# A change to a kernel

A Trainium2 kernel in raw Bass. Each change is traced through the code before it is run; then its result is given, and at the end why.

## The inputs

From the reference program:

~~~python
D_MODEL = 1024
BATCH = 1
SEQ = 128
DEPTH = 1
DEC_BATCH = 1
DEC_SEQ = 1024
PAST_LEN = 128
GRID_W = 64
NH = 4
DK = 128
DV = 256
D_A = NH * DV
CHUNK = 64
POOL_WINDOWS = (2, 4, 8, 16)
POOL_GROUP = 128
D_POOL = POOL_GROUP * len(POOL_WINDOWS)
D_FF = 2816
CONV_W = 3
EPS = 1e-6
IN_SIZES = (NH * DK, NH * DK, D_A, D_A, 2 * NH, 2 * NH, D_POOL, D_MODEL, D_MODEL)
IN_COLS = int(sum(IN_SIZES))
IN_SPLIT_POINTS = [int(s) for s in np.cumsum(IN_SIZES)[:-1]]
kernel_name = 'bidir_mlstm_pool_hybrid_diffusion_step'
_drawn_inputs = setup_inputs
def setup_inputs(seed: int = 0) -> dict:
    key = jax.random.key(seed)
    ks = jax.random.split(key, 32)
    nrm = lambda kk, shape, s: jax.random.normal(kk, shape, jnp.float32) * s
    gain = lambda kk, shape: 1.0 + 0.05 * jax.random.normal(kk, shape, jnp.float32)
    b_i = -1.0 + 0.1 * jax.random.normal(ks[10], (DEPTH, 2 * NH), jnp.float32)
    b_f = jnp.linspace(3.0, 6.0, 2 * NH, dtype=jnp.float32)[None, :] + 0.1 * jax.random.normal(ks[11], (DEPTH, 2 * NH), jnp.float32)
    return {
        'x_prompt': nrm(ks[0], (BATCH, SEQ, D_MODEL), 1.0),
        'x_sample': nrm(ks[1], (DEC_BATCH, DEC_SEQ, D_MODEL), 1.0),
        'state_C': nrm(ks[2], (DEC_BATCH, DEPTH, 2, NH, DK, DV), DK ** -0.5),
        'state_n': nrm(ks[3], (DEC_BATCH, DEPTH, 2, NH, DK), DK ** -0.5),
        'state_m': nrm(ks[4], (DEC_BATCH, DEPTH, 2, NH), 0.5),
        'c': nrm(ks[5], (DEC_BATCH, D_MODEL), 1.0),
        'c_ctx': nrm(ks[6], (D_MODEL,), 1.0),
        'w_ada': nrm(ks[7], (DEPTH, D_MODEL, 6 * D_MODEL), 0.5 * D_MODEL ** -0.5),
        'b_ada': nrm(ks[8], (DEPTH, 6 * D_MODEL), 0.02),
        'g_pre_mix': gain(ks[9], (DEPTH, D_MODEL)),
        'g_post_mix': gain(ks[12], (DEPTH, D_MODEL)),
        'g_pre_ffn': gain(ks[13], (DEPTH, D_MODEL)),
        'g_post_ffn': gain(ks[14], (DEPTH, D_MODEL)),
        'w_in': nrm(ks[15], (DEPTH, D_MODEL, IN_COLS), D_MODEL ** -0.5),
        'b_gates': jnp.concatenate([b_i, b_f], axis=-1),
        'g_head': gain(ks[16], (DEPTH, NH, DV)),
        'w_pool': nrm(ks[17], (DEPTH, len(POOL_WINDOWS), POOL_GROUP, POOL_GROUP), POOL_GROUP ** -0.5),
        'pool_scale': 1.0 + 0.1 * jax.random.normal(ks[18], (DEPTH, D_POOL), jnp.float32),
        'w_br_a': nrm(ks[19], (DEPTH, D_A, D_MODEL), D_A ** -0.5),
        'w_br_b': nrm(ks[20], (DEPTH, D_POOL, D_MODEL), D_POOL ** -0.5),
        'w_out': nrm(ks[21], (DEPTH, D_MODEL, D_MODEL), D_MODEL ** -0.5),
        'w_up': nrm(ks[22], (DEPTH, D_MODEL, 2 * D_FF), D_MODEL ** -0.5),
        'conv_w': nrm(ks[23], (DEPTH, CONV_W, 2 * D_FF), CONV_W ** -0.5),
        'conv_b': nrm(ks[24], (DEPTH, 2 * D_FF), 0.02),
        'w_down': nrm(ks[25], (DEPTH, D_FF, D_MODEL), D_FF ** -0.5),
    }
def setup_inputs(seed=0):
    import zlib
    import numpy as np
    out = dict(_drawn_inputs(seed))
    spreads = {}
    factors = {'state_C': 8.0,
     'state_n': 8.0,
     'state_m': 8.0,
     'g_post_mix': 3.6,
     'g_pre_ffn': 2.813,
     'g_post_ffn': 3.944,
     'g_head': 6.949,
     'conv_b': 7.567,
     'pool_scale': 2.842}
    for name, (base, spread) in spreads.items():
        noise = np.random.default_rng([zlib.crc32(name.encode()), seed]).standard_normal(out[name].shape)
        drawn = base * np.exp(spread * noise) if base else spread * noise
        out[name] = __import__('jax').numpy.asarray(drawn.astype(out[name].dtype))
    for name, factor in factors.items():
        out[name] = (out[name] * factor).astype(out[name].dtype)
    return out
~~~

## The kernel

This version passes the check below. Parts that the changes do not touch are left out, as marked.

~~~python
import numpy as np
import concourse.bass as bass
from concourse import mybir
F32 = mybir.dt.float32
F32R = mybir.dt.float32r
BF16 = mybir.dt.bfloat16
ALU = mybir.AluOpType
ACT = mybir.ActivationFunctionType
P = 128
DM = 1024
KD = DM // P
CTX = 128
LAT = 1024
T = CTX + LAT
NT = T // P
NB = 3
BW = T // NB
TB = BW // P
NH = 4
DK = 128
DV = 256
VW = DV + 1
# ... lines 23 to 32 left out
GR = 36
V_BADA, V_GPM, V_GQM, V_GPF, V_GQF, V_GH, V_PS, V_C = 0, 48, 56, 64, 72, 80, 88, 92
V_W0, V_W1, V_W2, V_CB = 108, 152, 196, 240
NV = 284
H_ID, H_SEL, H_MASK, H_POOL = 0, 128, 128 + 8 * 128, 128 + 10 * 128
# ... lines 38 to 74 left out
    return mains, seg_start
def build(nc, x_prompt, x_sample, state_C, state_n, state_m, c, c_ctx, w_ada, b_ada, g_pre_mix, g_post_mix,
          g_pre_ffn, g_post_ffn, w_in, b_gates, g_head, w_pool, pool_scale, w_br_a, w_br_b, w_out, w_up,
# ... lines 78 to 87 stand in the diff
    for s in range(1, NM):
        raw_items.append(("unit", s))
        if s <= 48 - ADA0:
# ... lines 91 to 98 left out
    use_of = {}
# ... lines 100 to 117 left out
    Q_P1 = 3 * len(uses)
    U_YA = len(uses)
# ... lines 120 to 128 left out
    base = [(nc.sbuf_base + 63) // 64 * 64]
    def place(name, shape, dt=F32, at=None):
        size = int(np.prod(shape[1:])) * (2 if dt == BF16 else 4)
        off = base[0] if at is None else at
        if at is None:
            base[0] += (size + 31) // 32 * 32
        return nc.alloc_sbuf_tensor_at(name, shape, dt, offset=off)
    ident = place("ident", [P, P])
    vT = place("vT", [P, NV])
# ... lines 138 to 143 left out
    stat = place("stat", [P, 4, NT])
# ... lines 145 to 147 left out
    H_hi = place("H_hi", [P, KD, T], F32R)
    H_lo = place("H_lo", [P, KD, T], F32R)
    ring_hi = place("ring_hi", [P, RS, 1024], F32R)
# ... lines 151 to 169 stand in the diff
    Wt = place("Wt", [P, 2, P])
    Et = place("Et", [P, 2, P])
    Pt = place("Pt", [P, 2, P])
    kw = place("kw", [P, 2, P])
    qs = place("qs", [P, 2, P])
    sel = place("sel", [P, 8, P], F32R)
    idbf = place("idbf", [P, P], BF16)
# ... lines 177 to 209 stand in the diff
    x1_dram = nc.dram_tensor("z_x1", (NT, P, DM), F32, kind="Internal").ap()
    S = lambda name: nc.alloc_semaphore(name)
    s_cst, s_vec, s_x, s_wg, s_st0 = S("s_cst"), S("s_vec"), S("s_x"), S("s_wg"), S("s_st0")
    landed = [S(f"landed{i}") for i in range(RS)]
    hi_ready, lo_ready, ada_used = S("hi_ready"), S("lo_ready"), S("ada_used")
    done0, evac0 = S("done0"), S("evac0")
    done1, evac1 = S("done1"), S("evac1")
    done2, evac2 = S("done2"), S("evac2")
    act_seq, dve_seq, pool_seq = S("act_seq"), S("dve_seq"), S("pool_seq")
    vec_done, cond_done, ada0_done, coef1 = S("vec_done"), S("cond_done"), S("ada0_done"), S("coef1")
    ss_done, rt_done, x_scaled = S("ss_done"), S("rt_done"), S("x_scaled")
    t_done, tl_done = S("t_done"), S("tl_done")
    g_lf, g_ready, g_pe, g_tok = S("g_lf"), S("g_ready"), S("g_pe"), S("g_tok")
    ones_done = S("ones_done")
    attB = S("attB")
    attA, attX, attP, attN, attC = S("attA"), S("attX"), S("attP"), S("attN"), S("attC")
# ... lines 226 to 232 stand in the diff
    coef2, gtb_pe, gtb_done = S("coef2"), S("gtb_pe"), S("gtb_done")
    x_in = [S("x_in0"), S("x_in1")]
    x1_ready, x1_stored = S("x1_ready"), [S("x1s0"), S("x1s1")]
# ... lines 236 to 242 stand in the diff
    s_outn = [S("s_outA"), S("s_outB")]
    def tile_cols(w, kt, c0):
        return w.rearrange("(k p) c -> p k c", p=P)[:, 0:kt, c0:c0 + P]
    cols_of = {"q": CQ, "k": CK, "v": CV, "o": CO, "u": CU, "ga": CGA, "gb": CGB}
    def unit_source(s):
# ... lines 248 to 259 stand in the diff
    def row_parts(b):
        return [(0, 1, CTX), (CTX, (BW - CTX) // ROW, ROW)] if b == 0 else [(0, BW // ROW, ROW)]
    def put_out(eng, t):
        eng.wait_ge(fin_o, t + 1)
        dst = y_prompt[0] if t == 0 else y_sample[0, (t - 1) * P:t * P, :]
        eng.dma_start(dst, acc[:, t, :]).then_inc(s_outn[t % 2], 16)
# ... lines 266 to 276 left out
    stage_no = {it: w for w, it in enumerate(stage_order())}
    def n_stage():
        return len(stage_no)
    NORM_AFTER = (4, 7, 8)
    def gate_rows(pe, coef, g0):
        pe.wait_ge(coef2, 1)
        for cond in range(2):
            if g0 + cond:
                pe.wait_ge(gtb_done, g0 + cond)
            for k in range(KD):
                mm = pe.matmul(ps[:, 6 + k // 4, (k % 4) * P:(k % 4 + 1) * P],
# ... lines 288 to 291 left out
    def evac_q(act, q0, dst, scale, exps, done, evac, ps_):
        for b in range(NB):
            act.wait_ge(done, q0 + b + 1)
            kw_ = {} if scale is None else {"scale": scale}
            act.activation(dst[:, b * BW:(b + 1) * BW], ps_[:, b, 0:BW], ACT.Copy, **kw_).then_inc(evac, 1)
            if b == 0:
                exps()
    def free_slot(eng, s):
        p = s - RS
        if p < 0:
# ... lines 302 to 317 stand in the diff
            for v in vecA:
                n = v.shape[0] // P
                sp.dma_start(vecs[at:at + n, 0, :], v.rearrange("(r p) -> r p", p=P)).then_inc(s_vec, 16)
                at += n
            for j, o, v in ((1, 0, conv_w[0, 0]), (1, 44, conv_w[0, 1]), (2, 0, conv_w[0, 2]), (2, 44, conv_b[0])):
                sp.dma_start(vecs[o:o + 44, j, :], v.rearrange("(r p) -> r p", p=P)).then_inc(s_vec, 16)
            sp.dma_start(X0[:, 0, :], x_prompt[0]).then_inc(s_x, 16)
            sp.dma_start(X0[:, 1:NT, :], x_sample[0].rearrange("(t p) d -> p t d", p=P)).then_inc(s_x, 16)
            for n, it in enumerate(raw_items):
# ... lines 327 to 332 left out
                if it[0] == "ada":
                    src, kt = tile_cols(w_ada[0], KD, it[1] * P), KD
                else:
                    src, kt = unit_source(it[1])
# ... lines 337 to 368 left out
        def _(pool):
# ... lines 370 to 376 left out
            for d in range(2):
                pool.dma_start(gbias[32 * d:32 * d + 4, 0:1], bg[4 * d:4 * d + 4, :]).then_inc(s_wg, 16)
                pool.dma_start(gbias[32 * d:32 * d + 4, 1:2], bg[8 + 4 * d:12 + 4 * d, :]).then_inc(s_wg, 16)
                pool.dma_start(m0t[32 * d:32 * d + 4, :], state_m[0, 0, d].rearrange("(r c) -> r c", c=1)).then_inc(s_wg, 16)
            pool.dma_start(wgate[:, :, :], w_in[0].rearrange("(k p) c -> p k c", p=P)[:, :, CG:CG + 16]).then_inc(s_wg, 16)
            pool.dma_start(poolM[:, :, :], consts[:, H_POOL:H_POOL + 8 * P].rearrange("p (m c) -> p m c", c=P)).then_inc(s_wg, 16)
# ... lines 383 to 390 stand in the diff
                for d in range(2):
                    pool.dma_start(Cst[:, d, 0:DV], state_C[0, 0, d, h]).then_inc(c_in, 16)
                    pool.dma_start(Cst[:, d, DV:VW], state_n[0, 0, d, h].rearrange("(r c) -> r c", c=1)).then_inc(c_in, 16)
                pool.wait_ge(attC, 18 * h + 2)
# ... lines 395 to 416 stand in the diff
                src = x_prompt[0] if t == 0 else x_sample[0, (t - 1) * P:t * P, :]
                pool.dma_start(xld[:, t % 2, :], src).then_inc(x_in[t % 2], 16)
                if t >= 1:
                    pool.wait_ge(x1_ready, t)
                    pool.dma_start(x1_dram[t - 1], X1[:, t - 1, :]).then_inc(x1_stored[(t - 1) % 2], 16)
            pool.wait_ge(x1_ready, NT)
            pool.dma_start(x1_dram[NT - 1], X1[:, NT - 1, :]).then_inc(x1_stored[(NT - 1) % 2], 16)
# ... lines 424 to 436 stand in the diff
                if q >= 3:
                    pe.wait_ge(evac0, q - 2)
            def mm3(out, whi, wlo, xhi, xlo, first, last):
# ... lines 440 to 442 left out
            def block_product(out, s, b, kt, xhi, xlo, pieces=None):
                r = s % RS
                for k in range(kt):
                    w = slice(k * P, (k + 1) * P)
                    tok = slice(b * BW, (b + 1) * BW)
                    mm = mm3(out, ring_hi[:, r, w], ring_lo[:, r, w], xhi[:, k, tok], xlo[:, k, tok], k == 0, k == kt - 1)
# ... lines 449 to 521 left out
            def hm_turn(h):
                pe.wait_ge(hscaled, h + 1)
                for j in range(2):
                    turn(None, lambda o, t, j=j: pe.transpose(o, hm[h % 2][:, t, j * P:(j + 1) * P], ident[:, :]),
                         3 * use_of[("hm", 2 * h + j)])
            for m, (kind, idx) in enumerate(mains):
# ... lines 528 to 558 left out
                if m and mains[m - 1][0] == "v":
                    vi = mains[m - 1][1]
                    pe.wait_ge(evac0, 3 * use_of[("main", m - 1)] + 3)
                    turn(None, lambda o, t: pe.transpose(o, sc[vi % 2][:, t * P:(t + 1) * P], ident[:, :]),
                         3 * use_of[("turn", vi)])
# ... lines 564 to 591 stand in the diff
                                 k == 0, k == KD - 1)
                    mm.then_inc(done0, 1)
            for d in range(KD):
                s = S_OUT + d
                pe.wait_ge(lo_ready, s + 1)
                for b in range(NB):
# ... lines 598 to 600 left out
                    for k in range(KD):
# ... lines 602 to 605 left out
                        mm = mm3(ps[:, b, 0:BW], ring_hi[:, r, w], ring_lo[:, r, w], H_hi[:, k, tok], H_lo[:, k, tok],
# ... lines 607 to 667 left out
        def _(act):
            seq = [0]
            def link(ins):
                seq[0] += 1
                ins.then_inc(act_seq, 1)
                act.wait_ge(act_seq, seq[0])
            def hi_split(s):
                if s >= S_FF:
                    return ff_hi(s - S_FF, None)
                n = raw_n(s)
                w = unit_width(s)
                act.wait_ge(landed[n % RS], 16 * (n // RS + 1))
                free_slot(act, s)
                act.activation(ring_hi[:, s % RS, 0:w], raw[:, n % RS, 0:w], ACT.Copy).then_inc(hi_ready, 1)
# ... lines 682 to 741 left out
            def evac_copy(q0, dst, scale=None, func=ACT.Copy):
                for b in range(NB):
                    act.wait_ge(done0, q0 + b + 1)
                    out = dst(b)
                    src = ps[:, b, 0:BW]
                    if len(out.shape) == 3:
                        src = src.rearrange("p (t s) -> p t s", s=P)
                    kw_ = {} if scale is None else {"scale": scale}
                    act.activation(out, src, func, **kw_).then_inc(evac0, 1)
            def hm_evac(h):
                for j in range(2):
                    item = ("hm", 2 * h + j)
                    st = stage_slot(item)
                    q0 = 3 * use_of[item]
                    evac_copy(q0, lambda b: stage[st][:, b * BW:(b + 1) * BW])
                    put(item, q0 + 3)
            def hm_norm(h):
                act.wait_ge(attN, 18 * (h + 1))
# ... lines 760 to 766 stand in the diff
            hi_split(1)
            for m, (kind, idx) in enumerate(mains):
                seg = m - SEG
# ... lines 770 to 773 left out
                if 1 <= m <= 48 - ADA0:
                    j = ADA0 + m - 1
                    act.wait_ge(ada_used, j + 1)
                    act.wait_ge(done0, q0 + 1)
                    act.activation(modT[:, j, :], ps[:, 0, 400:402], ACT.Identity, bias=vT[:, V_BADA + j:V_BADA + j + 1])
                if kind == "gates":
                    act.wait_ge(s_wg, 16 * 9)
# ... lines 781 to 792 stand in the diff
                    def exps():
                        h, i = seg // 9, seg % 9
                        e = h * 9 + i
# ... lines 796 to 822 left out
                if m and mains[m - 1][0] == "v":
                    vi = mains[m - 1][1]
                    q1 = 3 * use_of[("turn", vi)]
                    if vi == 0:
                        act.wait_ge(s_out, 32)
                    evac_copy(q1, lambda b: vaug[(vi // 2) % 2][:, b * TB:(b + 1) * TB, (vi % 2) * P:(vi % 2 + 1) * P])
                if m == 2:
                    act.wait_ge(g_pe, 1)
                    for src, dst, f, sc_ in ((3, a_tok, ACT.Copy, 1.0), (4, en_tok, ACT.Exp, -1.0)):
                        for d in range(2):
# ... lines 833 to 866 stand in the diff
                evac_copy(3 * (U_OUT + d), lambda b: yT[:, d, b * BW:(b + 1) * BW])
                if d == 0:
                    for cond in range(2):
                        act.wait_ge(gtb_pe, cond + 1)
                        act.activation(gtb1[:, cond, :], ps[:, 6:8, :].rearrange("p a b -> p (a b)"), ACT.Copy).then_inc(gtb_done, 1)
# ... lines 872 to 930 left out
        def _(dve):
            seq = [0]
            def link(ins):
                seq[0] += 1
                ins.then_inc(dve_seq, 1)
                dve.wait_ge(dve_seq, seq[0])
            def sub_hi(out, full, hi):
                return dve.tensor_tensor(out, full, hi.bitcast(F32), ALU.subtract)
            def lo_split(s):
                if s >= S_FF:
                    return ff_lo(s - S_FF, None)
                n, w = raw_n(s), unit_width(s)
                dve.wait_ge(hi_ready, s)
                sub_hi(ring_lo[:, s % RS, 0:w], raw[:, n % RS, 0:w], ring_hi[:, s % RS, 0:w]).then_inc(lo_ready, 1)
            def ff_lo(j, i):
                n0, r = N_FF + j, (S_FF + j) % RS
                dve.wait_ge(hi_ready, lin(S_FF + j, 12, i))
                sub_hi(ring_lo[:, r, :], raw[:, n0 % RS, :], ring_hi[:, r, :]).then_inc(lo_ready, 1)
            def rows(col, n):
# ... lines 950 to 956 stand in the diff
            dve.wait_ge(s_wg, 16 * 9)
            dve.memset(ring_hi[:, 0, :].bitcast(F32), 0.0)
            link(dve.memset(ring_lo[:, 0, :].bitcast(F32), 0.0))
# ... lines 960 to 974 left out
            def norm_lo(q0, n0, tile, b):
                for k in range(KD):
                    w = n0 + b * KD + k
                    dve.wait_ge(evac0, q0 + b * KD + k + 1)
                    tok = slice(b * BW, (b + 1) * BW)
                    sub_hi(H_lo[:, k, tok], tile[:, w % 2, :], H_hi[:, k, tok]).then_inc(tl_done, 1)
# ... lines 981 to 1002 stand in the diff
                dve.tensor_copy(mprev[bwd, 1:NT - 1], m3[bwd, 2:NT, 0])
                dve.tensor_tensor(aa, li, bb, ALU.subtract)
                link(dve.tensor_tensor(gg, bb, mm_, ALU.subtract))
                link(dve.tensor_tensor(yy.rearrange("p (t s) -> p t s", s=P), gg.rearrange("p (t s) -> p t s", s=P),
# ... lines 1007 to 1050 left out
            for m, (kind, idx) in enumerate(mains):
# ... lines 1052 to 1055 left out
                if m == SEG - 4:
                    dve.wait_ge(g_tok, 1)
                    dve.wait_ge(s_out, 32)
                    dve.memset(vaug[0][:, :, DV:VW], 1.0)
                    dve.memset(vaug[1][:, :, DV:VW], 1.0).then_inc(ones_done, 1)
                if seg >= 0:
                    h, i = seg // 9, seg % 9
# ... lines 1063 to 1068 stand in the diff
                        dve.wait_ge(hrt, 2 * h + 2)
                        link(dve.reciprocal(hstat[:, 0, :], hstat[:, 1, :]))
# ... lines 1071 to 1111 stand in the diff
                    dve.wait_ge(mixhi, b * KD + k + 1)
                    sub_hi(H_lo[:, k, tok], mixF[:, k, tok], H_hi[:, k, tok]).then_inc(mix_ready, 1)
            for d in range(KD):
# ... lines 1115 to 1119 left out
            for t in range(NT):
# ... lines 1121 to 1137 left out
                    scale_tile(t - 2)
                if t == NT - 1:
                    scale_tile(t - 1)
# ... lines 1141 to 1147 stand in the diff
                    ins.then_inc(dve_ff, 1)
                def settle():
                    dve.wait_ge(dve_ff, lin(n[0], 48, i))
                for half in range(2):
                    for j in splits[half]:
                        ff_lo(j, i)
                    tile = cv if half else cg
                    for b in range(NB):
                        dve.wait_ge(conv_a, lin(6 * f + 3 * half + b + 1, 24, i))
                        def tap(lo, nr, ln, shift):
                            out = tile[:, b * BW + lo:b * BW + lo + nr * ln].rearrange("p (r c) -> p r c", c=ln)
                            src = ps[:, b + 3 * half, lo:lo + nr * ln].rearrange("p (r c) -> p r c", c=ln)
                            if shift < 0:
                                out, src, w = out[:, :, 1:ln], src[:, :, 0:ln - 1], V_W0
                            else:
                                out, src, w = out[:, :, 0:ln - 1], src[:, :, 1:ln], V_W2
                            return dve.scalar_tensor_tensor(out=out, in0=src, scalar=vcol(w + NF * half + f, i), in1=out,
                                                            op0=ALU.mult, op1=ALU.add)
                        parts = row_parts(b)
                        for pt in parts:
                            step(tap(*pt, -1))
                        settle()
                        tok = slice(b * BW, (b + 1) * BW)
                        if half == 0:
                            for pt in parts:
                                ins = tap(*pt, 1)
                            ins.then_inc(conv_g, 1)
                        else:
                            for pt in parts:
                                step(tap(*pt, 1))
# ... lines 1178 to 1183 stand in the diff
            def add_halves(ch, t, i):
                for hb in range(2):
                    dve.wait_ge(done2, lin(NT + 18 * ch + 2 * t + hb + 1, 36, i))
                    cols = slice(hb * 512, (hb + 1) * 512)
                    dve.tensor_tensor(acc[:, t, cols], ps[:, 6 + hb, :], acc[:, t, cols], ALU.add).then_inc(evac2, 1)
            ff_up_dve(0, 0, 0, [[2], [3]], None)
            ff_up_dve(1, 1, 0, [[4], []], None)
            dve.wait_ge(acc_zero, 1)
            with dve.Fori(0, (NC - 1) // 2) as i:
# ... lines 1193 to 1212 stand in the diff
                if t:
                    finish(t - 1)
# ... lines 1215 to 1235 left out
~~~

## The check

Each version is built for the chip and then run in the instruction-level simulator with its race detector on. The run must end, and the outputs must be finite and agree with the reference within bounds. A version can fail by a data race, a semaphore race, a deadlock, NaN or inf, wrong values, a read of memory that it has not written, or a refusal by the build. The simulator fills memory that was never written with NaN and refuses most reads of bytes that still belong to an earlier tile.

## Change 1, to the kernel above

~~~diff
--- before.py
+++ after.py
@@ -78,10 +78,13 @@
           conv_w, conv_b, w_down, consts, y_prompt, y_sample, new_C, new_n, new_m):
     mains, SEG = plan()
     NM = len(mains)
+    SEG_P = SEG + NT * (NH - 1) + 3
     RS = 3
+    LS = 5
     ADA0 = 16
     S_BR = NM
-    S_OUT = S_BR + 16
+    S_YA = S_BR + 8
+    S_OUT = S_YA + 8
     S_FF = S_OUT + 8
     n_units = S_FF + 4 + 6 * (NC - 1) + 2
     raw_items = [("ada", a) for a in range(ADA0)]
@@ -151,19 +154,24 @@
     ring_lo = place("ring_lo", [P, RS, 1024], F32R)
     raw = place("raw", [P, RS, 1024])
     R = base[0]
-    QKVW = T + T + NT * VW
-    qT = [place(f"qT{i}", [P, T]) for i in range(2)]
-    kT = [place(f"kT{i}", [P, T]) for i in range(2)]
-    vaug = [place(f"vaug{i}", [P, NT, VW]) for i in range(2)]
+    qT, kT, vaug, hm = [None, None], [None, None], [None, None], [None, None]
+    for i in range(2):
+        base_of_head1 = base[0]
+        qT[i] = place(f"qT{i}", [P, T])
+        kT[i] = place(f"kT{i}", [P, T])
+        vaug[i] = place(f"vaug{i}", [P, NT, VW])
+        if i == 0:
+            SC0 = base[0]
+            sc = [place(f"sc{j}", [P, T]) for j in range(2)]
+        HM1 = base[0]
+        hm[i] = place(f"hm{i}", [P, NT, DV])
     stage = [place(f"stage{i}", [P, T]) for i in range(2)]
-    SC0 = base[0]
-    sc = [place(f"sc{i}", [P, T]) for i in range(2)]
-    HM0 = base[0]
-    hm = [place(f"hm{i}", [P, NT, DV]) for i in range(2)]
+    base_of_gates = base[0]
     GS = place("GS", [P, T], F32R)
     YS = place("YS", [P, T], F32R)
     a_tok = place("a_tok", [P, NT, 2, NH])
     en_tok = place("en_tok", [P, NT, 2, NH])
+    ST0 = base[0]
     Cst = place("Cst", [P, 2, VW])
     Cctx = place("Cctx", [P, 2, VW])
     AT0 = base[0]
@@ -177,33 +185,38 @@
     maskbf = place("maskbf", [P, 2, P], BF16)
     assert base[0] <= nc.sbuf_usable_end, (base[0], nc.sbuf_usable_end)
     X0 = place("X0", [P, NT, DM], at=R)
-    Gt = place("Gt", [P, 8, T], at=R)
-    vecs = place("vecs", [P, 3, P], at=AT0)
-    tsc = place("tsc", [P, 2, BW], at=SC0)
-    reset = place("reset", [P, T], at=HM0)
-    wgate = place("wgate", [P, KD, 16], at=HM0 + 4 * T)
-    gbias = place("gbias", [P, 2], at=HM0 + 4 * T + 512)
-    m0t = place("m0t", [P, 1], at=HM0 + 4 * T + 544)
-    mprev = place("mprev", [P, NT], at=HM0 + 4 * T + 576)
-    poolM = place("poolM", [P, 8, P], at=HM0 + 9216)
-    wpool = place("wpool", [P, 4, P], at=HM0 + 9216 + 4096)
+    Gt = [place(f"Gt{r}", [P, T], at=(R if r < 4 else base_of_head1) + (r % 4) * 4 * T) for r in range(8)]
+    vecs = place("vecs", [P, 3, P], at=AT0 + 2048)
+    tsc = place("tsc", [P, 2, BW], at=base_of_head1)
+    reset = place("reset", [P, T], at=ST0)
+    wgate = place("wgate", [P, KD, 16], at=ST0 + 4 * T)
+    gbias = place("gbias", [P, 2], at=ST0 + 4 * T + 512)
+    m0t = place("m0t", [P, 1], at=ST0 + 4 * T + 544)
+    mprev = place("mprev", [P, NT], at=ST0 + 4 * T + 576)
+    poolM = place("poolM", [P, 8, P], at=HM1)
+    mask32 = place("mask32", [P, 2 * P], at=HM1 + 6144)
+    wpool = place("wpool", [P, 4, P], at=HM1 + 4096)
     pT_hi = place("pT_hi", [P, 4, T], F32R, at=R)
-    pT_lo = place("pT_lo", [P, 4, T], F32R, at=R + 16 * T)
-    mixF = place("mixF", [P, KD, T], at=R + 32 * T)
-    ld = place("ld", [P, 4, T], at=R + 64 * T)
+    pF = place("pF", [P, 4, T], at=SC0)
+    pT_lo = place("pT_lo", [P, 4, T], F32R, at=SC0)
+    mixF = place("mixF", [P, KD, T], at=SC0 + 16 * T)
+    LD0 = base_of_gates
+    ld = place("ld", [P, LS, T], at=LD0)
+    assert SC0 + 16 * T == base_of_head1 and SC0 + 48 * T <= LD0 and LD0 + 4 * LS * T <= nc.sbuf_usable_end
     yT = place("yT", [P, KD, T], at=R)
-    X1 = place("X1", [P, NT, DM], at=R + 32 * T)
-    gtb1 = place("gtb1", [P, 2, DM], at=R + 64 * T)
-    xld = place("xld", [P, 2, DM], at=R + 64 * T + 8192)
-    tsc2 = place("tsc2", [P, 2, BW], at=R + 80 * T)
+    X1 = place("X1", [P, NT, DM], at=SC0 + 16 * T)
+    gtb1 = place("gtb1", [P, 2, DM], at=LD0)
+    xld = place("xld", [P, 2, DM], at=LD0 + 8192)
+    tsc2 = place("tsc2", [P, 2, BW], at=LD0 + 16 * T)
     acc = place("acc", [P, NT, DM], at=R)
-    fT_hi = place("fT_hi", [P, 2, 2, T], F32R, at=R + 32 * T)
-    fT_lo = place("fT_lo", [P, 2, 2, T], F32R, at=R + 48 * T)
-    cg = place("cg", [P, T], at=R + 64 * T)
-    cv = place("cv", [P, T], at=R + 68 * T)
-    x1ld = place("x1ld", [P, 2, DM], at=R + 64 * T)
-    gtb2 = place("gtb2", [P, 2, DM], at=R + 72 * T)
-    assert R + 72 * T + 8192 <= nc.sbuf_usable_end
+    FF0 = R + 4 * NT * DM
+    fT_hi = place("fT_hi", [P, 2, 2, T], F32R, at=FF0)
+    fT_lo = place("fT_lo", [P, 2, 2, T], F32R, at=FF0 + 16 * T)
+    cg = place("cg", [P, T], at=FF0 + 32 * T)
+    cv = place("cv", [P, T], at=FF0 + 36 * T)
+    x1ld = place("x1ld", [P, 2, DM], at=FF0 + 32 * T)
+    gtb2 = place("gtb2", [P, 2, DM], at=FF0 + 40 * T)
+    assert FF0 + 40 * T + 8192 <= nc.sbuf_usable_end
     ps = nc.alloc_psum_tensor("ps", [P, 8, 512], F32)
     Z = {k: nc.dram_tensor("z_" + k, (n, P, T), F32, kind="Internal").ap()
          for k, n in (("o", 8), ("ga", 8), ("gb", 8), ("hm", 8), ("pool", 4))}
@@ -226,7 +239,8 @@
     c_in, c_out = S("c_in"), S("c_out")
     hss, hrt, hscaled = S("hss"), S("hrt"), S("hscaled")
     stored = [S("stored0"), S("stored1")]
-    ld_in = [S(f"ld_in{i}") for i in range(4)]
+    ld_in = [S(f"ld_in{i}") for i in range(LS)]
+    pf_in, p_hi, p_lo = S("pf_in"), S("p_hi"), S("p_lo")
     ld_used = S("ld_used")
     sgm, hmx, hmhi = S("sgm"), S("hmx"), S("hmhi")
     mixed, mixhi, mix_ready = S("mixed"), S("mixhi"), S("mix_ready")
@@ -236,7 +250,7 @@
     ss2, rt2, vv2 = S("ss2"), S("rt2"), S("vv2")
     acc_zero = S("acc_zero")
     conv_a, conv_g, gel, conv_v, fhi, f_ready = S("conv_a"), S("conv_g"), S("gel"), S("conv_v"), S("fhi"), S("f_ready")
-    dve_ff, fin_ss, fin_rt, fin_o = S("dve_ff"), S("fin_ss"), S("fin_rt"), S("fin_o")
+    dve_ff, fin_ss, fin_rt, fin_m, fin_o = S("dve_ff"), S("fin_ss"), S("fin_rt"), S("fin_m"), S("fin_o")
     x1_in = [S("x1_in0"), S("x1_in1")]
     s_out = S("s_out")
     taps_done = S("taps_done")
@@ -248,12 +262,13 @@
         if s < NM:
             kind, idx = mains[s]
             return tile_cols(w_in[0], KD, cols_of[kind] + idx * P), KD
+        if s < S_YA:
+            return tile_cols(w_br_b[0], 4, (s - S_BR) * P), 4
         if s < S_OUT:
-            d = (s - S_BR) // 2
-            return (tile_cols(w_br_b[0], 4, d * P), 4) if (s - S_BR) % 2 == 0 else (tile_cols(w_br_a[0], KD, d * P), KD)
+            return tile_cols(w_br_a[0], KD, (s - S_YA) * P), KD
         return tile_cols(w_out[0], KD, (s - S_OUT) * P), KD
     def unit_width(s):
-        return 512 if S_BR <= s < S_OUT and (s - S_BR) % 2 == 0 else 1024
+        return 512 if S_BR <= s < S_YA else 1024
     w_up_t = w_up[0].rearrange("(k p) f -> p k f", p=P)
     def lin(at, step, i):
         return at if i is None else i * step + at
@@ -302,16 +317,16 @@
             return
         if p < S_BR or p >= S_OUT:
             eng.wait_ge(done0, unit_done_q(p))
-        elif (p - S_BR) % 2 == 0:
-            eng.wait_ge(done1, 3 * ((p - S_BR) // 2 + 1))
+        elif p < S_YA:
+            eng.wait_ge(done1, 3 * (p - S_BR + 1))
         else:
-            eng.wait_ge(done0, 3 * (U_YA + (p - S_BR) // 2 + 1))
+            eng.wait_ge(done0, 3 * (U_YA + p - S_YA + 1))
     with nc.Block() as block:
         @block.sync
         def _(sp):
             sp.dma_start(ident[:, :], consts[:, H_ID:H_ID + P]).then_inc(s_cst, 16)
             sp.dma_start(stage[1][:, 0:8 * P], consts[:, H_SEL:H_SEL + 8 * P]).then_inc(s_cst, 16)
-            sp.dma_start(sc[1][:, 0:2 * P], consts[:, H_MASK:H_MASK + 2 * P]).then_inc(s_cst, 16)
+            sp.dma_start(mask32[:, :], consts[:, H_MASK:H_MASK + 2 * P]).then_inc(s_cst, 16)
             vecA = [b_ada[0], g_pre_mix[0], g_post_mix[0], g_pre_ffn[0], g_post_ffn[0],
                     g_head[0].rearrange("h v -> (h v)"), pool_scale[0], c_ctx, c[0]]
             at = 0
@@ -383,8 +398,8 @@
             pool.dma_start(wpool[:, :, :], w_pool[0].rearrange("g c d -> c g d")).then_inc(s_wg, 16)
             pool.wait_ge(g_ready, 1)
             nm = new_m[0, 0]
-            pool.dma_start(nm[0].rearrange("(r c) -> r c", c=1), Gt[0:4, 4, CTX - 1:CTX]).then_inc(s_out, 16)
-            pool.dma_start(nm[1].rearrange("(r c) -> r c", c=1), Gt[32:36, 4, 0:1]).then_inc(s_out, 16)
+            pool.dma_start(nm[0].rearrange("(r c) -> r c", c=1), Gt[4][0:4, CTX - 1:CTX]).then_inc(s_out, 16)
+            pool.dma_start(nm[1].rearrange("(r c) -> r c", c=1), Gt[4][32:36, 0:1]).then_inc(s_out, 16)
             for h in range(NH):
                 if h:
                     pool.wait_ge(attN, 18 * h)
@@ -395,22 +410,35 @@
                 for d in range(2):
                     pool.dma_start(new_C[0, 0, d, h], Cctx[:, d, 0:DV]).then_inc(c_out, 16)
                     pool.dma_start(new_n[0, 0, d, h].rearrange("(r c) -> r c", c=1), Cctx[:, d, DV:VW]).then_inc(c_out, 16)
-            pool.wait_ge(evac0, Q_P1)
+                if h == NH - 1:
+                    pool.wait_ge(evac0, 3 * use_of[("hm", 2 * (NH - 2) + 1)] + 3)
+                    for g in range(4):
+                        w = stage_no[("pool", g)]
+                        pool.wait_ge(stored[w % 2], 16 * (w // 2 + 1))
+                        pool.dma_start(pF[:, g, :], Z["pool"][g]).then_inc(pf_in, 16)
+            pool.wait_ge(attN, 2 * NT * NH)
+            pool.wait_ge(attC, 2 * NT * NH)
             pool.wait_ge(c_out, 16 * 4 * NH)
             pool.wait_ge(s_out, 32)
-            n_st = n_stage()
-            for i in range(2):
-                pool.wait_ge(stored[i], 16 * ((n_st + 1 - i) // 2))
-            loads = [Z["pool"][g] for g in range(4)]
-            for k in range(KD):
-                loads += [Z["hm"][k], Z["o"][k]]
+            loads = []
             for d in range(KD):
-                loads += [Z["gb"][d], Z["ga"][d]]
-            for w, src in enumerate(loads):
-                if w >= 4:
-                    pool.wait_ge(ld_used, w - 3)
-                pool.dma_start(ld[:, w % 4, :], src).then_inc(ld_in[w % 4], 16)
-            pool.wait_ge(ld_used, 36)
+                loads += [("gb", d), ("o", d), ("hm", d)]
+            loads += [("ga", d) for d in range(KD)]
+            for w, (what, d) in enumerate(loads):
+                n = stage_no[(what, d)]
+                pool.wait_ge(stored[n % 2], 16 * (n // 2 + 1))
+                if w >= LS:
+                    last, e = loads[w - LS]
+                    if last == "gb":
+                        pool.wait_ge(evac1, NB * (e + 1))
+                    elif last == "o":
+                        pool.wait_ge(hmx, e + 1)
+                    elif last == "hm":
+                        pool.wait_ge(ld_used, e + 1)
+                    else:
+                        pool.wait_ge(ld_used, KD + e + 1)
+                pool.dma_start(ld[:, w % LS, :], Z[what][d]).then_inc(ld_in[w % LS], 16)
+            pool.wait_ge(ld_used, 2 * KD)
             for t in range(NT):
                 if t >= 2:
                     pool.wait_ge(ss2, 2 * (t - 2) + 2)
@@ -424,13 +452,17 @@
             pool.wait_ge(done2, NT)
             pool.memset(acc[:, :, :], 0.0).then_inc(acc_zero, 1)
             pool.wait_ge(f_ready, 3 * NF)
+            def x1_load(t):
+                pool.dma_start(x1ld[:, t % 2, :], x1_dram[t]).then_inc(x1_in[t % 2], 16)
+            x1_load(0)
+            x1_load(1)
             for t in range(NT):
-                if t >= 2:
-                    pool.wait_ge(fin_o, t - 1)
-                pool.dma_start(x1ld[:, t % 2, :], x1_dram[t]).then_inc(x1_in[t % 2], 16)
-                if t >= 1:
-                    put_out(pool, t - 1)
-            put_out(pool, NT - 1)
+                pool.wait_ge(fin_m, t + 1)
+                pool.wait_ge(x1_in[t % 2], 16 * (t // 2 + 1))
+                pool.tensor_tensor(acc[:, t, :], acc[:, t, :], x1ld[:, t % 2, :], ALU.add).then_inc(fin_o, 1)
+                put_out(pool, t)
+                if t + 2 < NT:
+                    x1_load(t + 2)
         @block.tensor
         def _(pe):
             def take0(q):
@@ -564,28 +596,31 @@
                 if m == 2:
                     pe.wait_ge(g_ready, 1)
                     for t in range(NT):
-                        pe.transpose(ps[:, 3, t * GR:(t + 1) * GR], Gt[0:GR, 6, t * P:(t + 1) * P], ident[0:GR, 0:GR])
+                        pe.transpose(ps[:, 3, t * GR:(t + 1) * GR], Gt[6][0:GR, t * P:(t + 1) * P], ident[0:GR, 0:GR])
                     for t in range(NT):
-                        mm = pe.transpose(ps[:, 4, t * GR:(t + 1) * GR], Gt[0:GR, 4, t * P:(t + 1) * P], ident[0:GR, 0:GR])
+                        mm = pe.transpose(ps[:, 4, t * GR:(t + 1) * GR], Gt[4][0:GR, t * P:(t + 1) * P], ident[0:GR, 0:GR])
                     mm.then_inc(g_pe, 1)
-            hm_turn(NH - 1)
             for d in range(KD):
-                s = S_BR + 2 * d
+                s = S_BR + d
                 if d == 0:
-                    pe.wait_ge(ld_used, 4)
+                    pe.wait_ge(p_lo, 4)
+                    pe.wait_ge(attN, 2 * NT * NH)
                 pe.wait_ge(lo_ready, s + 1)
                 for b in range(NB):
                     if d:
                         pe.wait_ge(evac1, 3 * (d - 1) + b + 1)
                     block_product(ps[:, 3 + b, 0:BW], s, b, 4, pT_hi, pT_lo).then_inc(done1, 1)
-                pe.wait_ge(lo_ready, s + 2)
+                if d == 1:
+                    hm_turn(NH - 1)
+            for d in range(KD):
+                s = S_YA + d
+                pe.wait_ge(lo_ready, s + 1)
                 for b in range(NB):
-                    q = 3 * (U_YA + d) + b
-                    take0(q)
-                    r = (s + 1) % RS
+                    take0(3 * (U_YA + d) + b)
+                    r = s % RS
                     for k in range(KD):
                         if d == 0 and b == 0:
-                            pe.wait_ge(ld_used, 4 + 2 * (k + 1))
+                            pe.wait_ge(ld_used, k + 1)
                         w = slice(k * P, (k + 1) * P)
                         tok = slice(b * BW, (b + 1) * BW)
                         mm = mm3(ps[:, b, 0:BW], ring_hi[:, r, w], ring_lo[:, r, w], H_hi[:, k, tok], H_lo[:, k, tok],
@@ -760,7 +795,8 @@
                 for t in range(NT):
                     if t:
                         act.wait_ge(hss, NT * h + t)
-                    act.activation(Wt[:, :, :].rearrange("p a b -> p (a b)"), hm[h % 2][:, t, :], ACT.Square,
+                    out = ps[:, 7, 0:DV] if h == NH - 1 else Wt[:, :, :].rearrange("p a b -> p (a b)")
+                    act.activation(out, hm[h % 2][:, t, :], ACT.Square,
                                    accum_out=hstat[:, 0, t:t + 1]).then_inc(hss, 1)
                 act.wait_ge(hrt, 2 * h + 1)
                 act.activation(hstat[:, 1, :], hstat[:, 0, :], ACT.Sqrt).then_inc(hrt, 1)
@@ -781,12 +817,12 @@
                     for b in range(NB):
                         tok = slice(b * BW, (b + 1) * BW)
                         act.wait_ge(done0, q0 + b + 1)
-                        act.activation(Gt[0:GR, 0, tok], ps[0:GR, b, 0:BW], ACT.Identity, bias=gbias[0:GR, 0:1])
-                        act.activation(Gt[0:GR, 1, tok], ps[64:64 + GR, b, 0:BW], ACT.Identity, bias=gbias[0:GR, 1:2]).then_inc(evac0, 1)
+                        act.activation(Gt[0][0:GR, tok], ps[0:GR, b, 0:BW], ACT.Identity, bias=gbias[0:GR, 0:1])
+                        act.activation(Gt[1][0:GR, tok], ps[64:64 + GR, b, 0:BW], ACT.Identity, bias=gbias[0:GR, 1:2]).then_inc(evac0, 1)
                     act.wait_ge(evac0, q0 + 3)
-                    link(act.activation(Gt[0:GR, 2, :], Gt[0:GR, 1, :], ACT.Abs))
-                    link(act.activation(Gt[0:GR, 2, :], Gt[0:GR, 2, :], ACT.Exp, scale=-1.0))
-                    act.activation(Gt[0:GR, 2, :], Gt[0:GR, 2, :], ACT.Ln, bias=1.0).then_inc(g_lf, 1)
+                    link(act.activation(Gt[2][0:GR, :], Gt[1][0:GR, :], ACT.Abs))
+                    link(act.activation(Gt[2][0:GR, :], Gt[2][0:GR, :], ACT.Exp, scale=-1.0))
+                    act.activation(Gt[2][0:GR, :], Gt[2][0:GR, :], ACT.Ln, bias=1.0).then_inc(g_lf, 1)
                     continue
                 first = [True]
                 if seg >= 0:
@@ -833,34 +869,33 @@
                             ins = act.activation(dst[:, :, d, :], ps[:, src, 0:NT * GR].rearrange("p (t r) -> p t r", r=GR)
                                                  [:, :, 32 * d:32 * d + NH], f, scale=sc_)
                     ins.then_inc(g_tok, 1)
+                if SEG_P <= m < SEG_P + 4:
+                    act.wait_ge(pf_in, 64)
+                    act.activation(pT_hi[:, m - SEG_P, :], pF[:, m - SEG_P, :], ACT.Copy).then_inc(p_hi, 1)
                 if seg >= 0 and seg % 9 == 8:
                     hm_norm(seg // 9)
-            hm_evac(NH - 1)
-            def landed_ld(eng, w):
-                eng.wait_ge(ld_in[w % 4], 16 * (w // 4 + 1))
-            for g in range(4):
-                landed_ld(act, g)
-                act.activation(pT_hi[:, g, :], ld[:, g, :], ACT.Copy).then_inc(hmhi, 1)
             def sig(w):
-                landed_ld(act, w)
-                act.activation(ld[:, w % 4, :], ld[:, w % 4, :], ACT.Sigmoid).then_inc(sgm, 1)
-            sig(5)
-            for k in range(KD):
-                if k + 1 < KD:
-                    sig(5 + 2 * (k + 1))
-                act.wait_ge(hmx, k + 1)
-                act.activation(H_hi[:, k, :], ld[:, (4 + 2 * k) % 4, :], ACT.Copy).then_inc(hmhi, 1)
+                act.wait_ge(ld_in[w % LS], 16 * (w // LS + 1))
+                act.activation(ld[:, w % LS, :], ld[:, w % LS, :], ACT.Sigmoid).then_inc(sgm, 1)
+            sig(0)
+            sig(1)
             for d in range(KD):
-                s = S_BR + 2 * d
-                hi_split(s + 2)
-                sig(20 + 2 * d)
-                sig(21 + 2 * d)
-                hi_split(s + 3)
+                hi_split(S_BR + d + 2)
+                act.wait_ge(hmx, d + 1)
+                act.activation(H_hi[:, d, :], ld[:, (3 * d + 2) % LS, :], ACT.Copy).then_inc(hmhi, 1)
+                if d + 1 < KD:
+                    sig(3 * (d + 1))
+                    sig(3 * (d + 1) + 1)
+                if d == 1:
+                    hm_evac(NH - 1)
+            for d in range(KD):
+                hi_split(S_YA + d + 2)
+                sig(3 * KD + d)
             for b in range(NB):
                 tok = slice(b * BW, (b + 1) * BW)
                 for k in range(KD):
                     if b == 0 and k == 0:
-                        act.wait_ge(ld_used, 36)
+                        act.wait_ge(ld_used, 2 * KD)
                     act.activation(H_hi[:, k, tok], mixF[:, k, tok], ACT.Copy).then_inc(mixhi, 1)
             for d in range(KD):
                 hi_split(S_OUT + d + 2)
@@ -950,7 +985,7 @@
                 return vT[:, col:col + n].unsqueeze(2).to_broadcast([P, n, 2])
             dve.wait_ge(s_cst, 48)
             dve.tensor_copy(idbf[:, :], ident[:, :])
-            dve.tensor_copy(maskbf[:, :, :], sc[1][:, 0:2 * P].rearrange("p (a b) -> p a b", b=P))
+            dve.tensor_copy(maskbf[:, :, :], mask32[:, :].rearrange("p (a b) -> p a b", b=P))
             dve.tensor_copy(sel[:, :, :], stage[1][:, 0:8 * P].rearrange("p (a b) -> p a b", b=P))
             dve.wait_ge(vec_done, 1)
             dve.tensor_copy(vT[:, :], ps[:, 3, 0:NV]).then_inc(vec_done, 1)
@@ -981,22 +1016,24 @@
             for b in range(NB):
                 norm_lo(0, 0, tsc, b)
             def gates():
-                link(dve.memset(Gt[0:GR, 3:5, :], 0.0))
+                dve.memset(Gt[3][0:GR, :], 0.0)
+                dve.wait_ge(tl_done, 24)
+                link(dve.memset(Gt[4][0:GR, :], 0.0))
                 dve.memset(GS[:, :].bitcast(F32), 0.0)
                 dve.memset(YS[:, :].bitcast(F32), 0.0)
                 dve.wait_ge(g_lf, 1)
-                li, lf, bb, mm_, gg, aa, yy = (Gt[0:GR, r, :] for r in (0, 1, 3, 4, 5, 6, 7))
-                link(dve.scalar_tensor_tensor(out=lf, in0=lf, scalar=0.0, in1=Gt[0:GR, 2, :], op0=ALU.min, op1=ALU.subtract))
+                li, lf, bb, mm_, gg, aa, yy = (Gt[r][0:GR, :] for r in (0, 1, 3, 4, 5, 6, 7))
+                link(dve.scalar_tensor_tensor(out=lf, in0=lf, scalar=0.0, in1=Gt[2][0:GR, :], op0=ALU.min, op1=ALU.subtract))
                 fwd, bwd = slice(0, 4), slice(32, 36)
-                dve.tensor_tensor_scan(Gt[fwd, 3, :], reset[fwd, :], Gt[fwd, 1, :], 0.0, ALU.mult, ALU.add)
-                dve.tensor_tensor_scan(Gt[bwd, 3, :][:, ::-1], reset[bwd, :][:, ::-1], Gt[bwd, 1, :][:, ::-1], 0.0,
+                dve.tensor_tensor_scan(Gt[3][fwd, :], reset[fwd, :], Gt[1][fwd, :], 0.0, ALU.mult, ALU.add)
+                dve.tensor_tensor_scan(Gt[3][bwd, :][:, ::-1], reset[bwd, :][:, ::-1], Gt[1][bwd, :][:, ::-1], 0.0,
                                        ALU.mult, ALU.add)
                 for rw, dr in ((fwd, 1), (bwd, -1)):
                     for lo, hi, init in ((0, CTX, 0.0), (CTX, T, m0t[rw, :])):
-                        a = [Gt[rw, r, lo:hi] if dr == 1 else Gt[rw, r, lo:hi][:, ::-1] for r in (4, 1, 0)]
+                        a = [Gt[r][rw, lo:hi] if dr == 1 else Gt[r][rw, lo:hi][:, ::-1] for r in (4, 1, 0)]
                         ins = dve.tensor_tensor_scan(a[0], a[1], a[2], init, ALU.add, ALU.max)
                 link(ins)
-                m3 = Gt[0:GR, 4, :].rearrange("p (t s) -> p t s", s=P)
+                m3 = Gt[4][0:GR, :].rearrange("p (t s) -> p t s", s=P)
                 dve.tensor_copy(mprev[fwd, 1:2], m0t[fwd, :])
                 dve.tensor_copy(mprev[bwd, NT - 1:NT], m0t[bwd, :])
                 dve.tensor_copy(mprev[fwd, 2:NT], m3[fwd, 1:NT - 1, P - 1])
@@ -1063,6 +1100,10 @@
                     attention_weights(h, i)
                     attention_outputs(h, i, 0)
                     attention_outputs(h, i, 1)
+                    if SEG_P <= m < SEG_P + 4:
+                        g = m - SEG_P
+                        dve.wait_ge(p_hi, g + 1)
+                        sub_hi(pT_lo[:, g, :], pF[:, g, :], pT_hi[:, g, :]).then_inc(p_lo, 1)
                     if i == 8:
                         dve.wait_ge(hss, NT * (h + 1))
                         dve.tensor_scalar(hstat[:, 0, :], hstat[:, 0, :], 1.0 / DV, EPS, ALU.mult, ALU.add).then_inc(hrt, 1)
@@ -1071,41 +1112,41 @@
                         for t in range(NT):
                             ins = dve.tensor_scalar(hm[h % 2][:, t, :], hm[h % 2][:, t, :], hstat[:, 0, t:t + 1], None, ALU.mult)
                         ins.then_inc(hscaled, 1)
-            dve.wait_ge(evac0, Q_P1)
+            dve.wait_ge(evac0, 3 * use_of[("main", NM - 1)] + 3)
             dve.scalar_tensor_tensor(out=coefA2[:, :, :], in0=modT[:, 32:40, :], scalar=1.0, in1=rows(V_GPF, KD),
                                      op0=ALU.add, op1=ALU.mult)
             dve.tensor_tensor(coefG1[:, :, :], modT[:, 16:24, :], rows(V_GQM, KD), ALU.mult)
             dve.tensor_tensor(coefG2[:, :, :], modT[:, 40:48, :], rows(V_GQF, KD), ALU.mult).then_inc(coef2, 1)
-            for g in range(4):
-                dve.wait_ge(hmhi, g + 1)
-                sub_hi(pT_lo[:, g, :], ld[:, g, :], pT_hi[:, g, :]).then_inc(ld_used, 1)
-            for k in range(KD):
-                w = 4 + 2 * k
-                dve.wait_ge(ld_in[w % 4], 16 * (w // 4 + 1))
-                dve.wait_ge(sgm, k + 1)
-                dve.scalar_tensor_tensor(out=ld[:, w % 4, :], in0=ld[:, w % 4, :], scalar=vT[:, V_GH + k:V_GH + k + 1],
-                                         in1=ld[:, (w + 1) % 4, :], op0=ALU.mult, op1=ALU.mult).then_inc(hmx, 1)
-                dve.wait_ge(hmhi, 4 + k + 1)
-                sub_hi(H_lo[:, k, :], ld[:, w % 4, :], H_hi[:, k, :]).then_inc(ld_used, 2)
             for d in range(KD):
-                s = S_BR + 2 * d
-                lo_split(s + 2)
-                wb, wa = (20 + 2 * d) % 4, (21 + 2 * d) % 4
-                dve.wait_ge(sgm, KD + 2 * d + 1)
+                wb, wo, wh = 3 * d % LS, (3 * d + 1) % LS, (3 * d + 2) % LS
+                dve.wait_ge(ld_in[wh], 16 * ((3 * d + 2) // LS + 1))
+                dve.wait_ge(sgm, 2 * d + 2)
+                dve.scalar_tensor_tensor(out=ld[:, wh, :], in0=ld[:, wh, :], scalar=vT[:, V_GH + d:V_GH + d + 1],
+                                         in1=ld[:, wo, :], op0=ALU.mult, op1=ALU.mult).then_inc(hmx, 1)
+                lo_split(S_BR + d + 2)
+                if d == 4:
+                    dve.wait_ge(evac0, Q_P1)
+                if d == 6:
+                    for i in range(2):
+                        dve.wait_ge(stored[i], 16 * ((len(stage_no) + 1 - i) // 2))
                 for b in range(NB):
                     tok = slice(b * BW, (b + 1) * BW)
                     dve.wait_ge(done1, 3 * d + b + 1)
-                    dve.tensor_tensor(ld[:, wb, tok], ps[:, 3 + b, 0:BW], ld[:, wb, tok], ALU.mult).then_inc(evac1, 1)
-                lo_split(s + 3)
-                dve.wait_ge(sgm, KD + 2 * d + 2)
+                    dve.tensor_tensor(mixF[:, d, tok], ps[:, 3 + b, 0:BW], ld[:, wb, tok], ALU.mult).then_inc(evac1, 1)
+                dve.wait_ge(hmhi, d + 1)
+                sub_hi(H_lo[:, d, :], ld[:, wh, :], H_hi[:, d, :]).then_inc(ld_used, 1)
+            for d in range(KD):
+                lo_split(S_YA + d + 2)
+                wa = (3 * KD + d) % LS
+                dve.wait_ge(sgm, 2 * KD + d + 1)
                 for b in range(NB):
                     tok = slice(b * BW, (b + 1) * BW)
                     q = 3 * (U_YA + d) + b + 1
                     dve.wait_ge(done0, q)
                     dve.tensor_tensor(ld[:, wa, tok], ps[:, b, 0:BW], ld[:, wa, tok], ALU.mult).then_inc(evac0, 1)
                     dve.wait_ge(evac0, q)
-                    ins = dve.tensor_tensor(mixF[:, d, tok], ld[:, wa, tok], ld[:, wb, tok], ALU.add)
-                ins.then_inc(ld_used, 2)
+                    ins = dve.tensor_tensor(mixF[:, d, tok], ld[:, wa, tok], mixF[:, d, tok], ALU.add)
+                ins.then_inc(ld_used, 1)
             for b in range(NB):
                 for k in range(KD):
                     tok = slice(b * BW, (b + 1) * BW)
@@ -1141,7 +1182,7 @@
                     scale_tile(t)
                 if t in NORM_AFTER:
                     norm_lo(Q_N2, 3 * KD, tsc2, NORM_AFTER.index(t))
-            def ff_up_dve(f, e, slot, splits, i):
+            def ff_up_dve(f, e, slot, splits, i, before_last=None):
                 n = [12 * f]
                 def step(ins):
                     n[0] += 1
@@ -1178,6 +1219,8 @@
                             settle()
                             dve.wait_ge(gel, lin(3 * f + b + 1, 12, i))
                             dve.tensor_tensor(cv[:, tok], cg[:, tok], cv[:, tok], ALU.mult).then_inc(conv_v, 1)
+                            if before_last and b == NB - 1:
+                                before_last()
                             dve.wait_ge(fhi, lin(3 * f + b + 1, 12, i))
                             sub_hi(fT_lo[:, slot, e, tok], cv[:, tok], fT_hi[:, slot, e, tok]).then_inc(f_ready, 1)
                 assert n[0] == 12 * (f + 1)
@@ -1193,20 +1236,19 @@
                 for cc in range(2):
                     j = 4 + 6 * cc
                     ff_up_dve(2 + 2 * cc, 0, 1 - cc, [[j + 1, j + 2], [j + 3]], i)
-                    ff_up_dve(3 + 2 * cc, 1, 1 - cc, [[j + 4], [j + 5]], i)
-                    ff_lo(j + 6, i)
-                    for t in range(NT):
+                    ff_up_dve(3 + 2 * cc, 1, 1 - cc, [[j + 4], [j + 5]], i, lambda: add_halves(cc, 0, i))
+                    for t in range(1, NT):
                         add_halves(cc, t, i)
+                        if t == 2:
+                            ff_lo(j + 6, i)
             ff_lo(5 + 6 * (NC - 1), None)
             def finish(t):
                 dve.wait_ge(fin_rt, 2 * t + 1)
                 dve.tensor_scalar(stat[:, 1, t:t + 1], stat[:, 0, t:t + 1], 1.0 / DM, EPS, ALU.mult, ALU.add).then_inc(fin_ss, 1)
                 dve.wait_ge(fin_rt, 2 * t + 2)
                 link(dve.reciprocal(stat[:, 3, t:t + 1], stat[:, 2, t:t + 1]))
-                link(dve.scalar_tensor_tensor(out=acc[:, t, :], in0=acc[:, t, :], scalar=stat[:, 3, t:t + 1],
-                                              in1=gtb2[:, 0 if t == 0 else 1, :], op0=ALU.mult, op1=ALU.mult))
-                dve.wait_ge(x1_in[t % 2], 16 * (t // 2 + 1))
-                dve.tensor_tensor(acc[:, t, :], acc[:, t, :], x1ld[:, t % 2, :], ALU.add).then_inc(fin_o, 1)
+                dve.scalar_tensor_tensor(out=acc[:, t, :], in0=acc[:, t, :], scalar=stat[:, 3, t:t + 1],
+                                         in1=gtb2[:, 0 if t == 0 else 1, :], op0=ALU.mult, op1=ALU.mult).then_inc(fin_m, 1)
             dve.wait_ge(gtb_done, 4)
             for t in range(NT):
                 add_halves(NC - 1, t, None)
~~~

### Trace

1. Hunks, in order.
- `SEG_P`, `LS = 5`, `S_YA`: constants and unit numbering.
- Per-head layout; `SC0`, `HM1`, `ST0`.
- Aliases moved: `Gt`, `tsc`, `reset`, `mixF`, `ld`, `X1`; new `mask32`, `pF`.
- Semaphores `ld_in[4]`, `pf_in`, `p_hi`, `p_lo`, `fin_m`.
- `unit_source`, `unit_width`, `free_slot` renumbered; mask load retargeted.
- Pool: `pF` loads, five-slot `ld` ring, final add.
- PE: branch loops split, `hm_turn(3)` after d=1.
- ACT: Square into bank 7, `pT_hi`, `sig` order.
- DVE: `Gt` memsets, `pT_lo`, `mixF`, `before_last`, `finish`.

2. Bytes from R, with 4T = 4608 and `vaug` padded to 9280. qT0 0, kT0 4608, vaug0 9216, SC0 18496, hm0 27712, qT1 36928, kT1 41536, vaug1 46144, HM1 55424, stage0 64640, stage1 69248, GS = LD0 73856, ST0 83648, AT0 87808, `sel` 92928, `maskbf` ends 97792. The same tiles are placed, so the total is unchanged. Asserts: 18496+18432 = 36928; 18496+55296 = 73792 ≤ 73856; `ld` ends 96896 < 97792. All hold.

3. Do early aliases collide? `X0` ends 36864, below `tsc` (36928–40000). `reset` 83648–88256, `wgate` to 88768, `mprev` to 88868, `vecs` 89856–91392: disjoint. `poolM` 55424, `wpool` 59520, `mask32` 61568–62592: disjoint, and `mask32` is read after `s_cst` 48. `Gt[4]` covers `tsc`; `dve.wait_ge(tl_done, 24)` equals NB·KD and precedes its memset. `Cst` lies over `reset`; its load follows `pool.wait_ge(g_ready, 1)`. `Gt[4]` is now qT1, read by the `s_out` DMAs; ACT waits `s_out` 32 at `vi == 0`. The position of the qT1 write in `plan()` is left out.

4. `pF` (18496–36928) covers `sc` and hm0. The loads follow `attC` 56 and `evac0` for `("hm", 5)`, the last turn of head 2 out of hm0, and each waits on its `stored` count. Four DMAs give `pf_in` 64, the full count. `pT_hi` (0–18432) covers qT0, kT0, vaug0 of head 2; pool passed `attN` 54 before issuing, and ACT writes after `pf_in`. Segments 30 to 33 lie below 36, so `p_lo` reaches 4. `pT_lo[:, g]` overwrites `pF[:, g]` element for element after `p_hi` g+1, and PE reads it as `pT_lo`. Where ACT runs `hm_evac(2)` relative to segment 30 is left out.

5. `ld` covers GS through most of `sel`. Pool waits `attN` 72, `attC` 72, `c_out` 256 first. Slot 3 (87680–92288) covers `Wt`; for h=3 the Square output goes to `ps[:, 7, 0:DV]`, an fp32 PSUM write by ScalarE, which the Trainium skill, "PSUM — Partial Sum Buffer", allows. That page also warns that two engines on one bank and quadrant collide. The Square follows `attN` 72, and PE's first write to banks 3–5 follows `attN` 72, where `hscaled` 4 stood before it in the old order. Neither waits `attC` 72. The attention banks and the order of `attN` and `attC` are left out.

6. Ring slots. w=5 (hm1, slot 0) follows gb0: `evac1` 3. w=6 follows o0: `hmx` 1. w=7 follows hm0: `ld_used` 1, raised after `hmhi` 1. w=24 follows o6: `hmx` 7. w=26 follows gb7: `evac1` 24. w=29 follows ga0: `ld_used` 9. The final value is 16 = 2·KD. One DMA per `ld_in` is in flight. `sgm`: gb_d is 2d+1, o_d is 2d+2, ga_d is 17+d, matching the DVE waits; the wait 2d+2 also covers the gb read.

7. Can the branch phase lock? d=0: loads 0–4 need only `stored`; ACT gives `sgm` 2 and `hi_split(S_BR+2)`; DVE gives `hmx` 1; PE gives `done1` 3; DVE gives `evac1` 3 and `ld_used` 1. d=1: load 5 lands, `hmx` 2, `sig(6)` and `sig(7)` have their slots free. PE runs `hm_turn(3)` on `hscaled` 4, raised earlier; ACT evacuates and stores hm6, hm7, first needed at w=20 and 23. `hi_split(S_YA+2)` waits `done1` 24, and the last split is S_OUT+1, which joins `hi_split(S_OUT + d + 2)`. No cycle appears.

8. `mixF` rows: 0 is qT1, 1 is kT1, 2–3 end at 55360 inside vaug1; all are written after `done1`, behind PE's `attN` 72. Row 4 enters hm1: `wait_ge(evac0, Q_P1)` at d=4. Row 6 (64576–69184) enters stage0, row 7 stage1: all `stored` counts at d=6. Is the same-engine read of `mixF[:, 7]` in the add ordered after its write? The Trainium skill, "VectorE: DVE Perf Modes", says program order alone does not do it. Pool passed `evac1` 24 at w=26, before w=31, whose sigmoid gives `sgm` 24. For d=0, w=23 passed `evac1` 21. Both chains close it.

9. `H_hi[:, 0]` and `H_lo[:, 0]` are rewritten without the old `Q_P1` wait. DVE waits `evac0` for main NM−1; ACT's evacuations wait `done0` inside the mains loop, ahead of this code. PE reads row k after `ld_used` k+1.

10. Late aliases. FF0 = 36864 = 32T, so the feed-forward tiles keep their addresses. `gtb1` and `xld` are written after `ld_used` 16; `tsc2` at 92288 clears `xld` (ends 90240). `X1` now ends at 73792, and `cg` starts at 73728: its first 64 bytes cover `X1[:, 8, 1008:1024]`, read by the last `x1_dram` store. The wait on `x1_stored` is left out, so no finding is drawn.

11. `before_last` waits `done2` for chunk cc, tile 0. By `4 + 6 * (NC - 1) + 2`, units j+4 and j+5 are the pair beyond four, and both are split inside this same `ff_up_dve` call, before the hook. `conv_v` is raised before the hook, so ACT's `fhi` is not held. `ff_lo(j + 6)` now follows three tiles of adds; `lo_ready` keeps its order. The lambda runs while `cc` is current.

12. Final add on GpSimd: all operands are in SBUF. t=0 waits `fin_m` 1 and `x1_in[0]` 16; `put_out` waits `fin_o` 1 before the store, and `x1_load(2)` follows that wait, so slot 0 has been read. t=8 waits `x1_in[0]` 80, the fifth load on that slot.

13. Weighing. No printed line yields a certain fault: asserts hold, counts agree, and each moved buffer has a printed wait. Open points rest on lines left out: bank 7 and banks 3–5 against the last state update, and the 64 shared bytes of `cg` and `X1`; either would show as a data race. The riskiest new access is PE's early write to banks 3–5, closed on the printed lines by `pe.wait_ge(attN, 2 * NT * NH)`. The version is expected to pass.

Verdict before the run: it passes the check (chance of passing: 60 in 100).

### Result

The version passed the check.

## Why change 1 passed

A near version failed with a data race:

~~~text
RaceCondition: Single-core race (core 0)
WRITE(Gt4_97) without proper synchronization with prior op READ(tsc_102) which is DVE instruction #44, but this WRITE is only synchronized with DVE instructions through #43.
Prior Instruction I-11191 : DVE TensorTensor wait:S[evac0]>=23 out=[dt.float32r@H_lo_62_set+7680:[[9216, 128], [1, 384]]] in=[dt.float32@tsc_102_set:[[768, 128], [1, 384]], dt.float32@H_hi_61_set+7680:[[9216, 128], [1, 384]]] op=AluOpType.subtract  update:S[tl_done]++1
Current Instruction I-11199 : DVE Memset out=[dt.float32@Gt4_97_set:[[1152, 36], [1, 1152]]] mode=Const constant=0  update:S[dve_seq]++1
~~~

From that version to this one:

~~~diff
--- before.py
+++ after.py
@@ -1018,4 +1018,5 @@
             def gates():
                 dve.memset(Gt[3][0:GR, :], 0.0)
+                dve.wait_ge(tl_done, 24)
                 link(dve.memset(Gt[4][0:GR, :], 0.0))
                 dve.memset(GS[:, :].bitcast(F32), 0.0)
~~~

The change splits `Gt` into eight rows and places rows 4 to 7 at `base_of_head1`, byte 36928 from R. It also moves `tsc` to that address (36928 to 40000), so `Gt[4]` covers it. Before the change `Gt` ended at 36864 and `tsc` lay at 46208, so the memset needed no guard.

`norm_lo(0, 0, tsc, b)` reads `tsc` NB·KD = 24 times on DVE, and each read raises `tl_done`. `gates()` then clears `Gt[4]` on the same engine. `dve.wait_ge(tl_done, 24)` holds that memset until all 24 reads have completed.

The near version lacks that line. Its message pairs the memset I-11199 on `Gt4_97` with the subtract I-11191 reading `tsc_102`. That read waits `evac0>=23` and writes `H_lo` at 7680 = 6·1152 + 2·384, so b=2, k=6, the 23rd read. The write was synchronized only through DVE instruction #43, and the read is #44.

The deciding rule comes from the message: a DVE write over bytes that an earlier DVE instruction reads needs a wait or an explicit drain, and program order does not count. The Trainium skill, "VectorE: DVE Perf Modes", measures the same-engine hazard for read-after-write and does not state it for write-after-read. Whether the near version would be harmed on a chip is not run.

The trace in hindsight. One claim of step 13 is false: not every moved buffer has a printed wait, since `X1` moved under the first 64 bytes of `cg` and step 10 found the `x1_stored` wait left out. The counts and byte ranges of steps 2 to 12 hold. Step 3 decided it: it placed `Gt[4]` over `tsc` and closed the overlap with `tl_done` 24 = NB·KD. Step 13 ranked PE's write to banks 3–5 as the riskiest access, while the near version failed on that step 3 overlap.

Steps 3, 4, 5 and 10 rested on left-out lines: the place of the qT1 write, `hm_evac(2)`, the attention banks, and the `x1_stored` wait. Step 11 inferred the unit numbering from `n_units`.

The pass settles, for the simulator's race detector only, bank 7, banks 3–5 and the 64 bytes shared by `cg` and `X1`.

To carry over. When a raw Bass change moves aliased SBUF tiles, compute each byte range anew. For every new overlap, find the wait that puts the first write after the last read of the earlier tenant, also when both run on the same engine.
